# A change to a kernel

A Trainium2 kernel in Tile for eight cores. Each change is traced through the code before it is run; then its result is given, and at the end why.

## The inputs

From the reference program:

~~~python
D_MODEL = 1024
BATCH = 1
SEQ = 1024
DEPTH = 2
CHUNK = 64
Q_BLOCK = 128
A_HEADS = 8
A_HEAD_DIM = 64
A_WIDTH = A_HEADS * A_HEAD_DIM
IDX_HEADS = 8
IDX_DIM = 64
TOPK_MAX = 256
B_WIDTH = 512
B_GROUPS = 8
SHORT_CONV = 3
C_WIDTH = 512
POOL_WINDOWS = (2, 4, 8, 16)
C_GROUPS = len(POOL_WINDOWS)
C_GROUP_DIM = C_WIDTH // C_GROUPS
D_HEADS = 8
D_NOPE = 64
D_ROPE = 32
D_V = 64
Q_LORA = 384
KV_LORA = 256
ROPE_BASE = 10000.0
D_FF = 2816
FFN_CONV = 3
LN_EPS = 1e-5
RMS_EPS = 1e-6
DN_ALPHA = (2 * DEPTH) ** 0.25
DN_BETA = (8 * DEPTH) ** -0.25
NEG = -1e30
EVEN_SIZES = (A_WIDTH, A_WIDTH, A_WIDTH, IDX_HEADS * IDX_DIM, IDX_DIM, IDX_HEADS,
              B_WIDTH, B_WIDTH, B_WIDTH)
EVEN_IN = sum(EVEN_SIZES)
EVEN_OUT = A_WIDTH + B_WIDTH
ODD_SIZES = (C_WIDTH, Q_LORA, KV_LORA, D_ROPE)
ODD_IN = sum(ODD_SIZES)
ODD_OUT = C_WIDTH + D_HEADS * D_V
N_EVEN = (DEPTH + 1) // 2
N_ODD = DEPTH // 2
kernel_name = "hybrid_streaming_dsa_shortconv_pool_mla"
~~~

The reference program's inputs, by name, type and shape, before any split over the cores:

~~~text
x: bfloat16 [1, 1024, 1024]
c: bfloat16 [1, 1024]
ada_w: bfloat16 [2, 1024, 6144]
ada_b: bfloat16 [2, 6144]
ln_mix_g: bfloat16 [2, 1024]
ln_mix_b: bfloat16 [2, 1024]
ln_ffn_g: bfloat16 [2, 1024]
ln_ffn_b: bfloat16 [2, 1024]
ev_w_in: bfloat16 [1, 1024, 3656]
ev_conv_w: bfloat16 [1, 3, 512]
ev_w_out: bfloat16 [1, 1024, 1024]
od_w_in: bfloat16 [1, 1024, 1184]
pool_w: bfloat16 [1, 4, 128, 128]
pool_scale: bfloat16 [1, 512]
q_norm_g: bfloat16 [1, 384]
w_uq: bfloat16 [1, 384, 768]
kv_norm_g: bfloat16 [1, 256]
w_ukv: bfloat16 [1, 256, 1024]
od_w_out: bfloat16 [1, 1024, 1024]
ffn_w_up: bfloat16 [2, 1024, 5632]
ffn_conv_w: bfloat16 [2, 3, 5632]
ffn_w_down: bfloat16 [2, 2816, 1024]
~~~

## The kernel

This version passes the check below. Parts that the changes do not touch are left out, as marked.

~~~python
import numpy as np
import ml_dtypes
from concourse import mybir
import concourse.bass as bass
from concourse.replica_groups import get_cc_xor_peer_info
AF = mybir.ActivationFunctionType
OP = mybir.AluOpType
AX = mybir.AxisListType
BF = mybir.dt.bfloat16
F16 = mybir.dt.float16
F32 = mybir.dt.float32
I16 = mybir.dt.int16
G8 = [list(range(8))]
BF2, F162 = "bf16 over two banks", "fp16 over two banks"
ALL8 = ("core_a", "core_b", "hbm")
ALPHA = 4 ** 0.25
NEG = -1e30
LN_EPS = 1e-5
RMS_EPS = 1e-6
QS = 96 ** -0.5
def input_shard_spec():
    return {
        "c": (None, ALL8),
        "ada_w": (None, ALL8, None),
        "w_uq": (None, None, ALL8),
        "w_ukv": (None, None, ALL8),
    }
def _tables():
# ... lines 29 to 44 left out
    for g, w in enumerate((2, 4, 8, 16)):
        for r in range(8):
            for i in range(128):
                tt = r * 128 + i
                cnt = min(tt + 1, w)
                for s in range(max(0, tt + 1 - w), tt + 1):
                    if s >= r * 128:
                        band[r, s - r * 128, g, i] += 1.0 / cnt
                    else:
                        halo[r, (r - 1) * 16 + s - (r * 128 - 16), g, i] += 1.0 / cnt
                band[r, i, g, i] -= 1.0
# ... lines 56 to 59 left out
    t["dmask"] = m.astype(bf)
    t["eye"] = np.eye(128).astype(bf)
    nf = np.ones((8, 128, 1), np.float32)
    nf[0] = 0
    t["notfirst"] = nf
    return t
def kernel(tc, ins, outs):
    nc = tc.nc
    V, A, P, T, SY = nc.vector, nc.scalar, nc.gpsimd, nc.tensor, nc.sync
    tabs = {n: nc.inline_tensor(a, name="tab_" + n) for n, a in _tables().items()}
    pid = nc.sync.partition_id()
    def tab(n):
        return tabs[n][bass.ds(pid, 1)].rearrange("o p ... -> (o p) ...")
    import contextlib
    es = contextlib.ExitStack()
    with es:
# ... lines 76 to 81 left out
        def phase(name):
            phs.close()
            ph[0] = phs.enter_context(tc.sbuf_pool(name=name, bufs=1, reuse_waits="tile"))
        def W(shape, name):
            return wp.tile([128] + shape, BF, name=name, tag="W", bufs=11)
        phase("m0")
        pp = es.enter_context(tc.psum_pool(name="pp", bufs=1))
        dp = es.enter_context(tc.tile_pool(name="dr", bufs=1, space=bass.MemoryType.DRAM))
        cnt = [0]
        def big(dt=F32):
            cnt[0] += 1
            if dt in (BF2, F162):
                return pp.tile([128, 2048], BF if dt == BF2 else F16, name=f"big{cnt[0]}", tag="big", bufs=3)
            return pp.tile([128, 1024], dt, name=f"big{cnt[0]}", tag="big", bufs=3)
        def sm(shape=(128, 512), dt=F32):
            cnt[0] += 1
            return pp.tile(list(shape), dt, name=f"sm{cnt[0]}", tag="sm", bufs=2)
        def ptile(shape, dt, name):
            return per.tile(shape, dt, name=name)
        def mtile(shape, dt, name):
            return ph[0].tile(shape, dt, name=name)
        def mt2(shape, dt, tag, bufs=2):
            cnt[0] += 1
            return ph[0].tile(shape, dt, name=f"{tag}{cnt[0]}", tag=tag, bufs=bufs)
        def wtile(shape, dt, tag, bufs=2):
            cnt[0] += 1
            return wk.tile(shape, dt, name=f"{tag}{cnt[0]}", tag=tag, bufs=bufs)
        gate_on = [None]
        def gated(inst):
            gate_on[0] = inst
        def load(dst, src):
            d = SY.dma_start(out=dst, in_=src)
            if gate_on[0] is not None:
                tc.add_manual_dep(d.ins, gate_on[0].ins.name, mybir.DependencyInfo(mybir.DependencyClass.Sync, mybir.DependencyReason.DATA), reason="pace prefetch")
                gate_on[0] = None
            return d
        class Group:
            def __init__(self, outs_):
                self.es = contextlib.ExitStack()
                self.cc = self.es.enter_context(tc.collective(replica_groups=G8, shared_outs=outs_, sems=len(outs_)))
                self.n = 0
            def send(self, out_ap, in_ap, pat, mode):
                r = self.cc.sems[self.n]
                self.n += 1
                inc = self.cc.remote_dma_broadcast_einops(out_ap, in_ap, remote_sem=r, **{mode: pat})
                self.cc.wait_inc(r, inc, acquire=[out_ap])
            def close(self):
                self.es.close()
        AG = ("R p f -> S p R f", "repeat")
# ... lines 131 to 139 left out
        eyeb = ptile([128, 128], BF, "eyeb")
        P.dma_start(out=eyeb[:], in_=tabs["eye"][:])
        eye = ptile([128, 128], F16, "eye")
        V.tensor_copy(eye[:], eyeb[:])
        x_t = ptile([128, 1024], BF, "x_t")
        SY.dma_start(out=x_t[:], in_=ins["x"][0][bass.ds(pid * 128, 128), :])
# ... lines 146 to 153 left out
        def load_small():
            for i, n in enumerate(("ln_mix_g", "ln_mix_b", "ln_ffn_g", "ln_ffn_b")):
                SY.dma_start(out=smB[16 * i:16 * i + 16], in_=ins[n].rearrange("l (b p) -> (l b) p", p=128))
            SY.dma_start(out=smB[64:68], in_=ins["pool_scale"].rearrange("l (b p) -> (l b) p", p=128))
            SY.dma_start(out=smB[68:71], in_=ins["q_norm_g"].rearrange("l (b p) -> (l b) p", p=128))
            SY.dma_start(out=smB[71:73], in_=ins["kv_norm_g"].rearrange("l (b p) -> (l b) p", p=128))
            SY.dma_start(out=smB[73:85], in_=ins["ev_conv_w"][0].rearrange("t (b p) -> (t b) p", p=128))
            for j in range(3):
                SY.dma_start(out=smB[85 + 12 * j:97 + 12 * j], in_=cw[:, bass.ds(fs_sy + 128 * j, 128)])
        wv = ins["ev_w_in"][0].rearrange("(k p) n -> p k n", p=128)
        wcols = {}
        def ld_win(a, b):
            t = W([8, b - a], f"win{a}")
            load(t[:], wv[:, :, a:b])
            wcols[a] = (t, b)
# ... lines 169 to 174 left out
        nf = ptile([128, 1], F32, "nf")
        negd = mtile([128, 1024], F16, "negd")
        def ld_wout(src, name):
            sv_ = src.rearrange("(k p) n -> p k n", p=128)
            ts = []
            for hf in range(2):
                t = W([8, 512], f"{name}{hf}")
                load(t[:], sv_[:, :, hf * 512:(hf + 1) * 512])
                ts.append(t)
            return ts
        def wslice(k, col, ncol):
            a = max(c for c in wcols if c <= col)
            t, b = wcols[a]
            assert col + ncol <= b
            return t[:, k, col - a:col - a + ncol]
# ... lines 190 to 192 left out
        V.tensor_copy(cond[:, 0:1], cond32[:])
        V.tensor_tensor(out=cond[:, 1:2], in0=cond32[:], in1=cond[:, 0:1], op=OP.subtract)
        mp = sm((128, 16, 2))
        for b in range(16):
            T.matmul(mp[:, b, :], ada0[:, b * 128:(b + 1) * 128], cond[:], start=True, stop=True)
        mpart = mtile([128, 16], F32, "mpart")
        V.tensor_reduce(out=mpart[:], in_=mp[:], op=OP.add, axis=AX.X)
        mall = mtile([128, 8, 16], F32, "mall")
        mall2 = mtile([128, 8, 80], F32, "mall2")
        kiT = mtile([128, 8, 2, 128], F16, "kiT")
        kT = mtile([128, 8, 4, 128], F16, "kT")
        vall = mtile([128, 8, 512], F16, "vall")
        kiT_f = kiT[:].rearrange("p r a f -> p r (a f)")
        kT_f = kT[:].rearrange("p r b f -> p r (b f)")
        g0 = Group([mall[:], kiT_f, kT_f, vall[:], mall2[:]])
        g0.send(mall[:], mpart[:], *AG)
        ptA = sm((128, 96), BF)
        T.transpose(ptA[:], smA[:], eyeb[0:96, 0:96])
        adab = ptile([128, 96], F32, "adab")
        V.tensor_copy(adab[:], ptA[:])
        mod = ptile([128, 96], F32, "mod")
        addv = ptile([128, 8, 3], F32, "addv")
        mulv = ptile([128, 8, 3], F32, "mulv")
        needv = ptile([128, 3], F32, "needv")
        thr3 = ptile([128, 3], F32, "thr3")
        thr3b = ptile([128, 3], F32, "thr3b")
        for i, v in enumerate((-16384.0, 16384.0, 0.5)):
            P.memset(thr3[:, i:i + 1], v)
        P.memset(needv[:, 0:2], 256.0)
        P.memset(needv[:, 2:3], -512.0)
        for it in range(8):
            q_ = 4.0 ** (7 - it)
            P.memset(mulv[:, it, 0:2], q_)
            P.memset(mulv[:, it, 2:3], -q_)
            for i, v in enumerate((-0.75, -2.25, 1.5) if it < 7 else (-1.0, 0.0, 0.0)):
                P.memset(addv[:, it, i:i + 1], v * q_)
        i8 = ptile([128, 8], F32, "i8")
        P.iota(i8[:], pattern=[[1, 8]], base=1, channel_multiplier=0, allow_small_or_imprecise_dtypes=True)
        def keep_warm(n, w=None):
            d = big()
            for _ in range(n):
                T.matmul(d[0:(128 if w is None else 1), 0:512], eye[:] if w is None else w, eye[:].rearrange("p (o f) -> p o f", o=1).broadcast_to([128, 4, 128]), start=True, stop=True)
        px = [big(BF), big(BF)]
        pxo = lambda k: px[k // 4][:, (k % 4) * 128:(k % 4 + 1) * 128]
        for k in range(8):
            T.transpose(pxo(k), x_t[:, k * 128:(k + 1) * 128], eyeb[:])
        pxh = sm((128, 8, 2), BF)
        for k in range(8):
            T.transpose(pxh[:, k, :], x_h[:, k * 128:(k + 1) * 128], eyeb[0:2, 0:2])
        keep_warm(8)
        mred = V.tensor_reduce(out=mod[:, 0:16], in_=mall[:].rearrange("p r j -> p j r"), op=OP.add, axis=AX.X)
        V.tensor_tensor(out=mod[:, 0:16], in0=mod[:, 0:16], in1=adab[:, 0:16], op=OP.add)
        V.tensor_scalar(out=mod[:, 8:16], in0=mod[:, 8:16], scalar1=1.0, scalar2=None, op0=OP.add)
        gated(mred)
        load(adm[:], tab("adm"))
        load_small()
        ld_win(512, 1024)
        ld_win(1024, 1536)
        hT0 = mtile([128, 8, 130], F16, "hT0")
        h32 = mt2([128, 8, 128], F32, "rel")
        hlo = mtile([128, 8, 128], F16, "hlo")
        for k in range(4):
            A.activation(h32[:, k, :], pxo(k), AF.Identity, bias=mod[:, k:k + 1], scale=mod[:, 8 + k:9 + k])
        for k in range(4, 8):
            V.tensor_scalar(out=h32[:, k, :], in0=pxo(k), scalar1=mod[:, 8 + k:9 + k], scalar2=mod[:, k:k + 1], op0=OP.mult, op1=OP.add)
        V.tensor_copy(hT0[:, 4:8, 2:130], h32[:, 4:8, :])
        A.activation(hT0[:, 0:4, 2:130], h32[:, 0:4, :], AF.Copy)
        for g in (1, 0):
            s4 = slice(4 * g, 4 * g + 4)
            V.tensor_tensor(out=hlo[:, s4, :], in0=h32[:, s4, :], in1=hT0[:, s4, 2:130], op=OP.subtract)
        xh = mtile([128, 8, 2], F32, "xh")
        A.activation(xh[:], pxh[:], AF.Copy)
        def evac(i, dst, src, scale=None):
            if i % 2 == 0:
                if scale is None:
                    A.activation(dst, src, AF.Copy)
                else:
                    A.activation(dst, src, AF.Copy, scale=scale)
            else:
                if scale is None:
                    V.tensor_copy(dst, src)
                else:
                    V.tensor_scalar(out=dst, in0=src, scalar1=scale, scalar2=None, op0=OP.mult)
        def projT(ps, col, ncol, n0=2, n1=130):
            for k in range(8):
                T.matmul(ps, wslice(k, col, ncol), hT0[:, k, n0:n1], start=(k == 0), stop=(k == 7))
        def projI(ps, col, ncol):
            for i, hx in enumerate((hT0[:, :, 2:130], hlo)):
                for k in range(8):
                    T.matmul(ps, wki[:, k, col:col + ncol], hx[:, k, :], start=(i + k == 0), stop=(i == 1 and k == 7))
        kimine = mtile([128, 2, 128], F16, "kimine")
        pk = sm((128, 128))
        projI(pk[:], 512, 128)
        A.activation(kimine[:, 0, :], pk[:], AF.Copy)
        kilo = V.tensor_tensor(out=kimine[:, 1, :], in0=pk[:], in1=kimine[:, 0, :], op=OP.subtract)
        g0.send(kiT_f, kimine[:].rearrange("p a f -> p (a f)"), *AG)
        gated(kilo)
# ... lines 290 to 295 left out
        for l_, c0 in ((0, 2048), (0, 4096), (1, 0), (1, 2048), (1, 4096)):
            t = W([2048], f"ada{l_}_{c0}")
            load(t[:], ins["ada_w"][l_][:, c0:c0 + 2048])
            ada_r.append(t)
        load(negd[:], tab("negdist"))
        w_out = ld_wout(ins["ev_w_out"][0], "wout")
        qiT = mtile([128, 2, 4, 128], F16, "qiT")
# ... lines 303 to 305 left out
        pq4 = pq[:].rearrange("p (b f) -> p b f", b=4)
        A.activation(qiT[:, 0], pq4, AF.Copy)
        V.tensor_tensor(out=qiT[:, 1], in0=pq4, in1=qiT[:, 0], op=OP.subtract)
        pw = sm((128, 8))
        for i, hx in enumerate((hT0[:, :, 2:130], hlo)):
            for k in range(8):
                T.matmul(pw[:], hx[:, k, :], wki[:, k, 640:648], start=(i + k == 0), stop=(i == 1 and k == 7))
        wi = ptile([128, 8], F32, "wi")
        V.tensor_scalar(out=wi[:], in0=pw[:], scalar1=float(8 ** -0.5 * 64 ** -0.5), scalar2=None, op0=OP.mult)
        I32 = mybir.dt.int32
        U16 = mybir.dt.uint16
# ... lines 317 to 320 left out
        for h in range(8):
            pr = big()
            po = 64 * (h % 2)
            for hf in range(2):
                r4 = slice(4 * hf, 4 * hf + 4)
                ps = pr[:, hf * 512:(hf + 1) * 512]
                qh, ql = qiT[po:po + 64, 0, h // 2, :], qiT[po:po + 64, 1, h // 2, :]
                T.matmul(ps, qh, kiT[po:po + 64, r4, 0, :], start=True, stop=False)
                T.matmul(ps, qh, kiT[po:po + 64, r4, 1, :], start=False, stop=False)
                T.matmul(ps, ql, kiT[po:po + 64, r4, 0, :], start=False, stop=True)
            rel = relp[h // 4] if h in (1, 4) else mt2([128, 1024], F32, "rel")
            A.activation(rel[:], pr[:], AF.Relu)
            if h in (1, 4):
                P.tensor_scalar(out=rel[:], in0=rel[:], scalar1=wi[:, h:h + 1], scalar2=None, op0=OP.mult)
                if h == 4:
                    P.tensor_tensor(out=rel[:], in0=rel[:], in1=relp[0][:], op=OP.add)
            else:
                V.scalar_tensor_tensor(out=sc[:], in0=rel[:], scalar=wi[:, h:h + 1], in1=(adm if h == 0 else sc)[:], op0=OP.mult, op1=OP.add)
        V.tensor_tensor(out=sc[:], in0=sc[:], in1=relp[1][:], op=OP.add)
        ptB = sm((128, 128), BF)
        T.transpose(ptB[:], smB[:], eyeb[:])
        sv = ptile([128, 128], F32, "sv")
        A.activation(sv[:], ptB[:], AF.Copy)
        kmine = mtile([128, 4, 128], F16, "kmine")
        pq = sm()
        for b in range(4):
            projT(pq[:, b * 128:(b + 1) * 128], 512 + 128 * b, 128)
        A.activation(kmine[:], pq[:].rearrange("p (b f) -> p b f", b=4), AF.Copy)
        g0.send(kT_f, kmine[:].rearrange("p b f -> p (b f)"), *AG)
        vmine = mtile([128, 512], F16, "vmine")
        pv = sm()
        for k in range(8):
            T.matmul(pv[:], hT0[:, k, 2:130], wslice(k, 1024, 512), start=(k == 0), stop=(k == 7))
        A.activation(vmine[:], pv[:], AF.Copy)
        g0.send(vall[:], vmine[:], *AG)
        srt = mt2([128, 1024], I32, "rel")
        scI = sc[:].bitcast(I32)
        V.tensor_scalar(out=srt[:], in0=scI, scalar1=31, scalar2=0x7FFFFFFF, op0=OP.arith_shift_right, op1=OP.bitwise_and)
        V.tensor_tensor(out=srt[:], in0=srt[:], in1=scI, op=OP.bitwise_xor)
        key = mtile([128, 1024], I16, "key")
        V.tensor_copy(key[:], srt[:].bitcast(I16).rearrange("p (n t) -> p n t", t=2)[:, :, 1])
        low = sc
        low_src = srt[:].bitcast(U16).rearrange("p (n t) -> p n t", t=2)[:, :, 0]
        qT = mtile([128, 4, 128], F16, "qT")
        pq = sm()
        for b in range(4):
            projT(pq[:, b * 128:(b + 1) * 128], 128 * b, 128)
        pq_q = pq
        mb = mtile([128, 1024], BF, "mb")
        cnt3 = ptile([128, 3], F32, "cnt3")
        dig = ptile([128, 1], F32, "dig")
        junk = relp[0][:].bitcast(BF)[:, 0:1024]
        def count4(it):
            A.activation(junk, key[:], AF.Sign, bias=thr3[:, 2:3], accum_out=cnt3[:, 2:3])
            for i in range(2):
                V.tensor_scalar(out=mb[:], in0=key[:], scalar1=thr3[:, i:i + 1], scalar2=0.0, op0=OP.is_ge, op1=OP.add, accum_out=cnt3[:, i:i + 1])
                if i == 0:
                    V.tensor_tensor(out=thr3b[:], in0=thr3[:], in1=addv[:, it, :], op=OP.add)
        def step4(it):
            V.scalar_tensor_tensor(out=cnt3[:], in0=cnt3[:], scalar=0.0, in1=needv[:], op0=OP.add, op1=OP.is_ge, accum_out=dig[:])
            V.scalar_tensor_tensor(out=thr3[:], in0=mulv[:, it, :], scalar=dig[:], in1=thr3b[:], op0=OP.mult, op1=OP.add)
        count4(0)
        A.activation(qT[:], pq_q[:].rearrange("p (b f) -> p b f", b=4), AF.Copy, scale=-0.125)
        step4(0)
        count4(1)
        slI = mtile([128, 8, 128], F16, "slI")
        for h in range(8):
            P.tensor_scalar(out=slI[:, h, :], in0=eye[:], scalar1=float(-2.0 ** -(h + 1)), scalar2=None, op0=OP.mult)
        ybT = mtile([128, 4, 128], F16, "ybT")
        for j in range(4):
            pb = big()
            projT(pb[:, 0:130], 2632 + 128 * j, 128, 0, 130)
            projT(pb[:, 142:270], 2120 + 128 * j, 128)
            projT(pb[:, 512:642], 3144 + 128 * j, 128, 0, 130)
            cgs = mt2([128, 130], F32, "cgs", bufs=1)
            xbs = mt2([128, 130], F32, "xbs", bufs=1)
            bgs = mt2([128, 128], F32, "bgs", bufs=1)
            A.activation(cgs[:], pb[:, 0:130], AF.Copy)
            A.activation(xbs[:], pb[:, 512:642], AF.Copy)
            A.activation(bgs[:], pb[:, 142:270], AF.Copy)
            if j in (1, 2):
                A.activation(low[:, (j - 1) * 512:j * 512], low_src[:, (j - 1) * 512:j * 512], AF.Copy, bias=1.0)
            step4(1 + 2 * j)
            if j < 3:
                count4(2 + 2 * j)
                step4(2 + 2 * j)
                count4(3 + 2 * j)
            P.tensor_tensor(out=cgs[:], in0=cgs[:], in1=xbs[:], op=OP.mult)
            P.tensor_scalar(out=cgs[:, 0:2], in0=cgs[:, 0:2], scalar1=nf[:], scalar2=None, op0=OP.mult)
            a0 = mt2([128, 128], F32, "a0", bufs=1)
            a1 = mt2([128, 128], F32, "a1", bufs=1)
            P.tensor_scalar(out=a0[:], in0=cgs[:, 0:128], scalar1=sv[:, 73 + j:74 + j], scalar2=None, op0=OP.mult)
            P.tensor_scalar(out=a1[:], in0=cgs[:, 1:129], scalar1=sv[:, 77 + j:78 + j], scalar2=None, op0=OP.mult)
            P.tensor_tensor(out=a0[:], in0=a0[:], in1=a1[:], op=OP.add)
            P.tensor_scalar(out=a1[:], in0=cgs[:, 2:130], scalar1=sv[:, 81 + j:82 + j], scalar2=None, op0=OP.mult)
            P.tensor_tensor(out=a0[:], in0=a0[:], in1=a1[:], op=OP.add)
            P.tensor_tensor(out=ybT[:, j, :], in0=a0[:], in1=bgs[:], op=OP.mult)
        mp2t = sm()
        mp2 = mp2t[:, 0:160].rearrange("p (b t) -> p b t", t=2)
        for b in range(80):
            T.matmul(mp2[:, b, :], ada_r[b // 16][:, (b % 16) * 128:(b % 16 + 1) * 128], cond[:], start=True, stop=True)
        mpart2 = mtile([128, 80], F32, "mpart2")
        thr = ptile([128, 1], F32, "thr")
        ccnt = ptile([128, 2], F32, "ccnt")
        V.tensor_reduce(out=mpart2[:], in_=mp2, op=OP.add, axis=AX.X)
        g0.send(mall2[:], mpart2[:], *AG)
        g0.close()
        admkey = float((np.array(-9e29, np.float32).view(np.int32) ^ 0x7FFFFFFF) >> 16)
        V.tensor_scalar(out=thr[:], in0=thr3[:, 0:1], scalar1=admkey, scalar2=None, op0=OP.max)
        V.tensor_scalar(out=mb[:], in0=key[:], scalar1=thr[:], scalar2=0.0, op0=OP.is_gt, op1=OP.add, accum_out=ccnt[:, 0:1])
        tok = ptile([128, 1], F16, "tok")
        V.tensor_copy(tok[:], ccnt[:, 0:1])
        tie = low
        V.scalar_tensor_tensor(out=tie[:], in0=key[:], scalar=thr[:], in1=low[:], op0=OP.is_equal, op1=OP.mult)
        m8 = ptile([128, 8], F32, "m8")
        V.max(out=m8[:], in_=tie[:])
        V.tensor_scalar(out=ccnt[:, 0:1], in0=ccnt[:, 0:1], scalar1=-1.0, scalar2=256.0, op0=OP.mult, op1=OP.add)
        V.scalar_tensor_tensor(out=m8[:], in0=i8[:], scalar=ccnt[:, 0:1], in1=m8[:], op0=OP.is_equal, op1=OP.mult, accum_out=ccnt[:, 1:2])
        V.tensor_scalar(out=ccnt[:, 1:2], in0=ccnt[:, 1:2], scalar1=0.5, scalar2=None, op0=OP.max)
        V.tensor_scalar(out=mb[:], in0=key[:], scalar1=thr[:], scalar2=-NEG, op0=OP.is_le, op1=OP.mult)
        V.scalar_tensor_tensor(out=mb[:], in0=tie[:], scalar=ccnt[:, 1:2], in1=mb[:], op0=OP.is_lt, op1=OP.mult)
        upv = ins["ffn_w_up"].rearrange("l (k p) (a f) -> l p a k f", p=128, a=2)
        def load_fw(l, alloc):
            fw = {}
            for part in (1, 0):
                fw[part] = alloc([8, 384], f"fw{l}{part}")
                load(fw[part][:], upv[l][:, part, :, bass.ds(fs_sy, 384)])
            return fw
        def load_fd(l, alloc, b0=0, b1=22):
            fd = []
            dv = ins["ffn_w_down"][l].rearrange("(b p) n -> p b n", p=128)
            for b in range(b0, b1, 4):
                e = min(b1, b + 4)
                t = alloc([e - b, 1024], f"fd{l}{b}")
                load(t[:], dv[:, b:e])
                fd.append(t)
            return fd
        mod16 = ptile([128, 96], F16, "mod16")
        GB = {}
        def modulation():
            m2a = mtile([128, 4, 80], F32, "m2a")
            P.tensor_tensor(out=m2a[:], in0=mall2[:, 0:4, :], in1=mall2[:, 4:8, :], op=OP.add)
            P.tensor_tensor(out=m2a[:, 0:2, :], in0=m2a[:, 0:2, :], in1=m2a[:, 2:4, :], op=OP.add)
            gated(P.tensor_tensor(out=mod[:, 16:96], in0=m2a[:, 0, :], in1=m2a[:, 1, :], op=OP.add))
            fw = load_fw(0, W)
            fd = load_fd(0, W)
            P.tensor_tensor(out=mod[:, 16:96], in0=mod[:, 16:96], in1=adab[:, 16:96], op=OP.add)
            P.tensor_copy(mod16[:], mod[:])
            for i, (sc_c, sh_c, g_c, b_c) in enumerate(((32, 24, 0, 16), (56, 48, 32, 48), (80, 72, 8, 24))):
                gb = ptile([128, 16], F32, f"gb{i}")
                P.tensor_scalar(out=gb[:, 8:16], in0=mod[:, sc_c:sc_c + 8], scalar1=1.0, scalar2=None, op0=OP.add)
                P.tensor_tensor(out=gb[:, 0:8], in0=gb[:, 8:16], in1=sv[:, g_c:g_c + 8], op=OP.mult)
                P.tensor_tensor(out=gb[:, 8:16], in0=gb[:, 8:16], in1=sv[:, b_c:b_c + 8], op=OP.mult)
                P.tensor_tensor(out=gb[:, 8:16], in0=gb[:, 8:16], in1=mod[:, sh_c:sh_c + 8], op=OP.add)
                GB[i] = gb
            return fw, fd
        def gate_half(gate, i, h, pg):
            gc = (16, 40, 64, 88)[i]
            for k in range(4):
                c_ = gc + 4 * h + k
                T.matmul(pg[:, k * 128:(k + 1) * 128], mod16[:, c_:c_ + 1].broadcast_to([128, 128]), eye[:], start=True, stop=True)
            A.activation(gate[:, 512 * h:512 * h + 512], pg, AF.Identity, bias=1.0)
        def gate_tile():
            return wtile([128, 1024], F16, "gate", bufs=2)
        def make_gate(i):
            gate = gate_tile()
            for h in range(2):
                gate_half(gate, i, h, big()[:, 0:512])
            return gate
        def fold(E, t, gate, h=None, ks=None):
            ap = t[:] if ks is None else t[:, ks, :]
            n, w = ap.shape[1], ap.shape[2]
            g_ = gate[:] if h is None else gate[:, 512 * h:512 * h + 512]
            return E.tensor_tensor(out=ap.bitcast(F16), in0=ap, in1=g_.rearrange("p (o f) -> p o f", o=1).broadcast_to([128, n, w]), op=OP.mult)
        def add_scaled(ys, r, first, hfs=(0, 1)):
            for hf in hfs:
                for i, e_ in enumerate(ea):
                    T.matmul(ys[hf], e_[:], r[:, hf * 512:(hf + 1) * 512], start=first and i == 0, stop=False)
        ea = []
        for i_ in range(2):
            e_ = ptile([128, 128], F16, f"ea{i_}")
            a_hi = float(np.float16(ALPHA))
            P.tensor_scalar(out=e_[:], in0=eye[:], scalar1=a_hi if i_ == 0 else ALPHA - a_hi, scalar2=None, op0=OP.mult)
            ea.append(e_)
        py = sm()
        rsum = ptile([128, 16], F32, "rsum")
        def qk(h):
            po = 64 * (h % 2)
            pl = pls[h % 2]
            for hf in range(2):
                T.matmul(pl[:, hf * 512:(hf + 1) * 512], slI[:, h, :], negd[:, hf * 512:(hf + 1) * 512], start=True, stop=False)
            for hf in range(2):
                T.matmul(pl[:, hf * 512:(hf + 1) * 512], qT[po:po + 64, h // 2, :], kT[po:po + 64, 4 * hf:4 * hf + 4, h // 2, :], start=False, stop=True)
            return pl
        def soft(h, pl):
            lm = mt2([128, 1024], F32, "rel")
            mx = wtile([128, 1], F32, "mx")
            V.tensor_tensor_reduce(out=lm[:], in0=pl[:], in1=mb[:], scale=1.0, scalar=3e38, op0=OP.add, op1=OP.min, accum_out=mx[:])
            pe = relp[0][:].bitcast(F16)[:, h % 2 * 1024:h % 2 * 1024 + 1024]
            A.activation(pe[:], lm[:], AF.Exp, bias=mx[:], scale=-1.0, accum_out=rsum[:, h:h + 1])
            return pe
        def tr_(h, pe):
            pt = ptb
            for b in range(8):
                T.transpose(pt[:, b * 128:(b + 1) * 128], pe[:, b * 128:(b + 1) * 128], eye[:])
            pts = relp[1][:].bitcast(F16)[:, h % 2 * 1024:h % 2 * 1024 + 1024]
            V.tensor_copy(pts[:], pt[:])
            return pts
        def pv_(h, pts):
            for b in range(8):
                T.matmul(py[:, h * 64:(h + 1) * 64], pts[:, b * 128:(b + 1) * 128], vall[:, b, h * 64:(h + 1) * 64], start=(b == 0), stop=(b == 7))
        def out_proj(w, lhs, ys, first, last, hfs=(0, 1)):
            for hf in hfs:
                for i, (kk, l) in enumerate(lhs):
                    T.matmul(ys[hf], l, w[hf][:, kk, :], start=(first and i == 0), stop=(last and i == len(lhs) - 1))
        pls = [big(), big()]
        ptw = big()
        ptb = ptw[:].bitcast(F16)[:, 0:1024]
        for h in range(2):
            qk(h)
        for _ in range(12):
            T.matmul(ptw[0:1, 0:512], tok[:], eye[:].rearrange("p (o f) -> p o f", o=1).broadcast_to([128, 4, 128]), start=True, stop=True)
        pes, ptss = {}, {}
        for h in range(8):
            pes[h] = soft(h, pls[h % 2])
            if h >= 1:
                ptss[h - 1] = tr_(h - 1, pes[h - 1])
            if h < 6:
                qk(h + 2)
            if h >= 2:
                pv_(h - 2, ptss[h - 2])
            if h == 1:
                fw, fd = modulation()
                gate0 = wtile([128, 1024], F32, "lnt", bufs=1)
            if h in (1, 2):
                hf = h - 1
                gate_half(gate0, 0, hf, mp2t[:])
                fold(P, w_out[hf], gate0, hf, slice(4, 8))
                fold(P, w_out[hf], gate0, hf, slice(0, 4))
                w_out[hf] = w_out[hf][:].bitcast(F16)
        V.reciprocal(rsum[:, 8:16], rsum[:, 0:8])
        ys = [sm()[:], big()[:, 0:512]]
        yb_ = [(4 + j, ybT[:, j, :]) for j in range(4)]
        out_proj(w_out, yb_, ys, True, False, (0,))
        ptss[7] = tr_(7, pes[7])
        pv_(6, ptss[6])
        out_proj(w_out, yb_, ys, True, False, (1,))
        pv_(7, ptss[7])
        add_scaled(ys, x_t, False)
        ya = mtile([128, 512], F16, "ya")
        V.tensor_tensor(out=ya[:].rearrange("p (h f) -> p h f", h=8), in0=py[:].rearrange("p (h f) -> p h f", h=8), in1=rsum[:, 8:16].rearrange("p (h o) -> p h o", o=1).broadcast_to([128, 8, 64]), op=OP.mult)
        pt = big(F16)
        for b in range(4):
            T.transpose(pt[:, b * 128:(b + 1) * 128], ya[:, b * 128:(b + 1) * 128], eye[:])
        yaT = mtile([128, 4, 128], F16, "yaT")
        V.tensor_copy(yaT[:], pt[:, 0:512].rearrange("p (b f) -> p b f", b=4))
        out_proj(w_out, [(b, yaT[:, b, :]) for b in range(4)], ys, False, True)
        negh = ptile([128, 1], F32, "negh")
        V.memset(negh[:], -0.5)
        def ln_stats(ys, t=None):
            st = wtile([128, 2, 6], F32, "lnst")
            for h in range(2):
                V.bn_stats(out=st[:, h, :], in_=ys[h])
                if t is not None:
                    A.activation(t[:, 512 * h:512 * h + 512], ys[h], AF.Copy)
            mv = wtile([128, 2], F32, "lnmv")
            V.bn_aggr(out=mv[:], in_=st[:])
            V.tensor_scalar(out=mv[:, 1:2], in0=mv[:, 1:2], scalar1=LN_EPS, scalar2=None, op0=OP.add)
            P.tensor_tensor(out=mv[:, 1:2], in0=mv[:, 1:2], in1=negh[:], op=OP.pow)
            return mv
        def lnorm(ys, out_bf):
            t = wtile([128, 1024], F32, "lnt", bufs=1)
            mv = ln_stats(ys, t)
            for h in range(2):
                hs = slice(512 * h, 512 * h + 512)
                V.tensor_scalar(out=out_bf[:, hs], in0=t[:, hs], scalar1=mv[:, 0:1], scalar2=mv[:, 1:2], op0=OP.subtract, op1=OP.mult)
            return t, mv
        def rowvec(name, l):
            r = wtile([128, 1024], BF, "row", bufs=2)
            P.dma_start(out=r[:], in_=ins[name][l:l + 1, :].broadcast_to([128, 1024]))
            return r
        def rows(kind, l):
            return rowvec(f"ln_{kind}_g", l), rowvec(f"ln_{kind}_b", l)
        def new_resid(t, mv, g, b):
            am = wtile([128, 2], F32, "am")
            V.tensor_scalar(out=am[:, 0:1], in0=mv[:, 1:2], scalar1=ALPHA, scalar2=None, op0=OP.mult)
            V.scalar_tensor_tensor(out=am[:, 1:2], in0=mv[:, 0:1], scalar=-1.0, in1=am[:, 0:1], op0=OP.mult, op1=OP.mult)
            A.activation(t[:], t[:], AF.Identity, scale=am[:, 0:1], bias=am[:, 1:2])
            V.tensor_tensor(out=t[:], in0=t[:], in1=g[:], op=OP.mult)
            A.activation(warm[:], am[:, 0:1], AF.Silu)
        def split_hi(t):
            A.activation(rh[:], t[:], AF.Copy)
        def split_lo(t):
            P.tensor_tensor(out=rl[:], in0=t[:], in1=rh[:], op=OP.subtract)
        def add_resid(ys, hfs=(0, 1)):
            for hf in hfs:
                for r_ in (rh, rl):
                    T.matmul(ys[hf], eye[:], r_[:, hf * 512:(hf + 1) * 512], start=False, stop=False)
        def to_hT(n_bf, gb, hT):
            for g in range(2):
                pab = (big(F16), big(F16)) if g == 0 else (sm((128, 256), F16), sm((128, 256), F16))
                for i in range(4):
                    k = 4 * g + i
                    T.transpose(pab[i % 2][:, (i // 2) * 128:(i // 2 + 1) * 128], n_bf[:, k * 128:(k + 1) * 128], eye[:])
                for i in range(4):
                    k = 4 * g + i
                    src = pab[i % 2][:, (i // 2) * 128:(i // 2 + 1) * 128]
                    if i % 2 == 0:
                        A.activation(hT[:, k, :], src, AF.Identity, bias=gb[:, 8 + k:9 + k], scale=gb[:, k:k + 1])
                    else:
                        V.tensor_scalar(out=hT[:, k, :], in0=src, scalar1=gb[:, k:k + 1], scalar2=gb[:, 8 + k:9 + k], op0=OP.mult, op1=OP.add)
        def ffn(l, hT, fw, fd, gate, t, b_row, after_send, prefetch, prefetch2, pre_fw, pre_fd):
            hAll = [ph[0].tile([128, 8, 2, 128], F16, name=f"hAll{l}_{i}", tag=f"hAll{i}") for i in range(4)]
            actg = [ph[0].tile([128, 8, 128], F16, name=f"actg{l}_{j}", tag=f"actg{j}") for j in range(3)]
# ... lines 635 to 646 left out
            ys = [sm()[:], sm()[:]]
            add_scaled(ys, b_row, True)
            fmm = [None]
            def up(pu, part, j, ks):
                for k in ks:
                    for hf in range(2):
                        m = T.matmul(pu[:, hf * 512:(hf + 1) * 512], fw[part][:, k, j * 128:(j + 1) * 128], hAll[k // 2][:, 4 * hf:4 * hf + 4, k % 2, :], start=(k == 0), stop=(k == 7))
                        if k == 4 and fmm[0] is None:
                            fmm[0] = m
            def conv(pu, part, j):
                base = 85 + 12 * j + 6 * l + part
                acc = ph[0].tile([128, 1024], F32, name=f"acc{l}{part}{j}", tag=f"acc{part}", bufs=2)
                if part == 1 and j == 0:
                    raw = ph[0].tile([128, 1024], F32, name=f"raw{l}", tag="sg", bufs=1)
                    A.activation(raw[:], pu[:], AF.Copy)
                    pu = raw
                A.activation(acc[:], pu[:], AF.Copy, scale=sv[:, base + 4:base + 5])
                V.scalar_tensor_tensor(out=acc[:, 1:1024], in0=pu[:, 0:1023], scalar=sv[:, base + 2:base + 3], in1=acc[:, 1:1024], op0=OP.mult, op1=OP.add)
                V.scalar_tensor_tensor(out=acc[:, 2:1024], in0=pu[:, 0:1022], scalar=sv[:, base:base + 1], in1=acc[:, 2:1024], op0=OP.mult, op1=OP.add)
                return acc
            def down(j):
                for hf in range(2):
                    for R in range(8 if j == 2 else 7):
                        blk = 3 * R + j if R < 7 else 21
                        T.matmul(ys[hf], actg[j][:, R, :], fd[blk // 4][:, blk % 4, hf * 512:(hf + 1) * 512], start=False, stop=(j == 2 and R == 7))
            pus = {}
            order = [(part, j) for j in range(3) for part in (1, 0)]
# ... lines 674 to 682 left out
            for i, pj in enumerate(order[:5]):
# ... lines 684 to 688 left out
                if part == 0:
                    act = ph[0].tile([128, 8, 128], F16, name=f"act{l}{j}", tag="act", bufs=2)
                    af = act[:].rearrange("p r f -> p (r f)")
                    sg = ph[0].tile([128, 1024], F32, name=f"sg{l}{j}", tag="sg", bufs=1)
# ... lines 693 to 698 left out
            acc = ph[0].tile([128, 1024], F32, name=f"acc{l}last", tag="acc0", bufs=2)
            act = ph[0].tile([128, 8, 128], F16, name=f"act{l}2", tag="act", bufs=2)
            af = act[:].rearrange("p r f -> p (r f)")
            sg = ph[0].tile([128, 1024], F32, name=f"sg{l}2", tag="sg", bufs=1)
# ... lines 703 to 708 left out
            for hf in range(2):
                pre_ = A.activation(acc[:, 512 * hf:512 * hf + 512], ph2[hf][:, 0:512], AF.Copy, scale=sv[:, base + 4:base + 5])
            pre_fd(pre_)
            A.activation(sg[:], accs[(1, 2)][:], AF.Silu)
# ... lines 713 to 733 left out
        rh = w2.tile([128, 1024], F16, name="rh")
        rl = w2.tile([128, 1024], F16, name="rl")
        def W2(shape, name):
            return w2.tile([128] + shape, BF, name=name, tag="W2", bufs=4)
# ... lines 738 to 763 left out
        def pre_fw(inst):
            gated(inst)
            M1["fw"] = load_fw(1, W2)
        def pre_fd(inst):
            gated(inst)
            M1["fd"] = load_fd(1, W2, 0, 4)
        rw = rows("mix", 0)
        def pre_m1b(inst):
            gated(inst)
            M1["o_out"] = ld_wout(ins["od_w_out"][0], "oout")
# ... lines 774 to 786 left out
        def oproj(ps, c0, c1):
            for k in range(8):
                T.matmul(ps, hT[:, k, :], ocols[c0][:, k, :], start=(k == 0), stop=(k == 7))
        V.tensor_scalar(out=uq[:, :, 96:112], in0=uq[:, :, 80:96], scalar1=-1.0, scalar2=None, op0=OP.mult)
# ... lines 791 to 807 left out
        uta = dp.tile([8, 16, 512], F16, name="uta")
# ... lines 809 to 811 left out
        def rms(i, ps, n):
            A.activation(sqj[:, 0:n], ps[:, 0:n], AF.Square, scale=n ** -0.5, accum_out=ssq[:, i:i + 1])
            P.tensor_scalar(out=ssq[:, 2 + i:3 + i], in0=ssq[:, i:i + 1], scalar1=RMS_EPS, scalar2=None, op0=OP.add)
            P.tensor_tensor(out=ssq[:, 2 + i:3 + i], in0=ssq[:, 2 + i:3 + i], in1=negh[:], op=OP.pow)
        def lat_out(blocks, pt):
            for i, b in enumerate(blocks):
                src = pt[:, i * 128:(i + 1) * 128]
                if b == 5:
                    V.tensor_copy(latT[:, 5, :], src)
                else:
                    V.tensor_scalar(out=latT[:, b, :], in0=src, scalar1=sv[:, 68 + b:69 + b], scalar2=None, op0=OP.mult)
        rms(0, pkv, 256)
        rms(1, pql, 384)
        V.tensor_copy(krs[:], pkv[:, 256:288])
        V.tensor_tensor(out=kra[:], in0=krs[:], in1=krt[:, 0:32], op=OP.mult)
        V.tensor_tensor(out=krb[:, 0:16], in0=krs[:, 16:32], in1=krt[:, 32:48], op=OP.mult)
        V.tensor_tensor(out=krb[:, 16:32], in0=krs[:, 0:16], in1=krt[:, 48:64], op=OP.mult)
        V.tensor_tensor(out=lat[:, 704:736], in0=kra[:], in1=krb[:], op=OP.add)
        V.tensor_tensor(out=lat[:, 736:768], in0=kra[:], in1=krb[:], op=OP.add)
        V.tensor_scalar(out=lat[:, 384:640], in0=pkv[:, 0:256], scalar1=ssq[:, 2:3], scalar2=None, op0=OP.mult)
        pt = big(F16)
        for i, b in enumerate((5, 3, 4)):
            T.transpose(pt[:, i * 128:(i + 1) * 128], lat[:, b * 128:(b + 1) * 128], eye[:])
        A.activation(lat[:, 0:384], pql[:], AF.Copy, scale=ssq[:, 3:4])
        g_, b_ = rw
        am = wtile([128, 2], F32, "am")
        V.tensor_scalar(out=am[:, 0:1], in0=mv[:, 1:2], scalar1=ALPHA, scalar2=None, op0=OP.mult)
        V.scalar_tensor_tensor(out=am[:, 1:2], in0=mv[:, 0:1], scalar=-1.0, in1=am[:, 0:1], op0=OP.mult, op1=OP.mult)
        A.activation(t[:], t[:], AF.Identity, scale=am[:, 0:1], bias=am[:, 1:2])
        A.activation(warm[:], warm[:], AF.Exp)
        lat_out((5, 3, 4), pt)
        fold(V, o_out[0], gate, 0, slice(4, 8))
        g1.send(kvA_f, latT[:, 3:6].rearrange("p k f -> p (k f)"), *AG)
        pt = big(F16)
        for b in range(3):
            T.transpose(pt[:, b * 128:(b + 1) * 128], lat[:, b * 128:(b + 1) * 128], eye[:])
        lat_out((0, 1, 2), pt)
        g1.send(qA_f, latT[:, 0:3].rearrange("p k f -> p (k f)"), *AG)
        fold(V, o_out[1], gate, 1)
        o_out = [o_[:].bitcast(F16) for o_ in o_out]
        P.tensor_tensor(out=t[:], in0=t[:], in1=g_[:], op=OP.mult)
        pu = sm()
        oproj(pu[:], 0, 512)
        u_bf = mtile([128, 512], F16, "u_bf")
        A.activation(u_bf[:], pu[:], AF.Copy)
        split_hi(t)
        utd = dp.tile([16, 512], F16, name="utd")
        P.dma_start(out=utd[:], in_=u_bf[112:128, :])
# ... lines 860 to 863 left out
        for hf in range(2):
# ... lines 865 to 869 left out
        V.tensor_copy(kvA[0:64, 0:4, 2, :], pkn[0:64, 0:512].rearrange("p (r f) -> p r f", r=4))
        A.activation(kvA[0:64, 4:8, 2, :], pkn[0:64, 512:1024].rearrange("p (r f) -> p r f", r=4), AF.Copy)
        pqd = big()
        qTd = mtile([128, 1024], F16, "qTd")
        for hf in (0, 1):
# ... lines 875 to 880 left out
        for hf in (0, 1):
            V.tensor_tensor(out=qTd[:, hf * 512:(hf + 1) * 512], in0=pqd[:, hf * 512:(hf + 1) * 512], in1=qrt[:, hf * 512:(hf + 1) * 512], op=OP.mult)
        A.activation(vd[:], pvd[:].rearrange("p (r f) -> p r f", r=8), AF.Copy)
        fw, fd = M1["fw"], M1["fd"] + load_fd(1, W2, 4, 8) + load_fd(1, W, 8, 16)
        po_ = sm()
        yd = mtile([128, 8, 64], F16, "yd")
        dsum = ptile([128, 16], F32, "dsum")
        def mqk(blocks):
            pl = big()
            for g, i in enumerate(blocks):
                n, o = 128 * (i + 1), 512 * g
                for h0 in range(0, n, 512):
                    h1 = min(n, h0 + 512)
                    last = h1 == n
                    T.matmul(pl[:, o + h0:o + h1], qTd[:, i * 128:(i + 1) * 128], kTd[:, h0 // 128:h1 // 128, :], start=True, stop=not last)
                    if last:
                        T.matmul(pl[:, o + n - 128:o + n], eye[:], dmask[:], start=False, stop=True)
            return pl
        def msoft(blocks, pl):
            pe = mt2([128, 1024], F16, "pe")
            mxs = []
            for g, i in enumerate(blocks):
                mx = wtile([128, 1], F32, "mx")
                V.tensor_reduce(out=mx[:], in_=pl[:, 512 * g:512 * g + 128 * (i + 1)], op=OP.max, axis=AX.X, negate=True)
                mxs.append(mx)
            o = 0
            for g, i in enumerate(blocks):
                n = 128 * (i + 1)
                A.activation(pe[:, o:o + n], pl[:, 512 * g:512 * g + n], AF.Exp, bias=mxs[g][:], accum_out=dsum[:, i:i + 1])
                o += n
            return pe
        def mtr(blocks, pe):
            c = sum(i + 1 for i in blocks)
            pt = big(F16)
            for b in range(c):
                T.transpose(pt[:, b * 128:(b + 1) * 128], pe[:, b * 128:(b + 1) * 128], eye[:])
            pts = mt2([128, 1024], F16, "pts")
            V.tensor_copy(pts[:, 0:c * 128], pt[:, 0:c * 128])
            return pts
        def mpv(blocks, pts):
            o = 0
            for i in blocks:
                for b in range(i + 1):
                    T.matmul(po_[:, i * 64:(i + 1) * 64], pts[:, (o + b) * 128:(o + b + 1) * 128], vd[:, b, :], start=(b == 0), stop=(b == i))
                o += i + 1
        mo = [(2,), (5,), (7,), (6,), (4,), (3,), (1, 0)]
        pl = mqk(mo[0])
        pes, ptss = {}, {}
        for n_ in range(9):
            if n_ < 7:
                pes[n_] = msoft(mo[n_], pl)
            if n_ < 6:
                pl = mqk(mo[n_ + 1])
            if 1 <= n_ < 8:
                ptss[n_ - 1] = mtr(mo[n_ - 1], pes[n_ - 1])
            if n_ >= 2:
                mpv(mo[n_ - 2], ptss[n_ - 2])
            if n_ == 2:
                pb = sm()
                for g in range(4):
                    gs = slice(g * 128, (g + 1) * 128)
                    T.matmul(pb[:, gs], u_bf[:, gs], band[:, g, :], start=True, stop=False)
                    T.matmul(pb[:, gs], utl[:, gs], halo[:, g, :], start=False, stop=True)
                pld = mtile([128, 4, 128], F16, "pld")
                A.activation(pld[:], pb[:].rearrange("p (g f) -> p g f", g=4), AF.Copy)
            if n_ == 3:
                pm = sm()
                for g in range(4):
                    T.matmul(pm[:, g * 128:(g + 1) * 128], plw[:, g, :], pld[:, g, :], start=True, stop=True)
                ycT = mtile([128, 4, 128], F16, "ycT")
                yc_ = [(g, ycT[:, g, :]) for g in range(4)]
# ... lines 952 to 967 left out
        V.tensor_tensor(out=yd[:], in0=po_[:].rearrange("p (r f) -> p r f", r=8), in1=dsum[:, 8:16].rearrange("p (r o) -> p r o", o=1).broadcast_to([128, 8, 64]), op=OP.mult)
# ... lines 969 to 971 left out
        pt = big(F16)
# ... lines 973 to 984 left out
        def after1():
            new_resid(t, mv, *rw)
        fin_rows = []
        def final_rows(inst):
            fin_rows.extend([rowvec("ln_ffn_g", 1), rowvec("ln_ffn_b", 1)])
            for o in oall:
                P.memset(o[:], 0.0)
# ... lines 992 to 996 left out
        V.scalar_tensor_tensor(out=nm[:], in0=mv[:, 0:1], scalar=-1.0, in1=mv[:, 1:2], op0=OP.mult, op1=OP.mult)
# ... lines 998 to 1025 left out
~~~

## The check

Each version is built for the chip and then run in the instruction-level simulator with its race detector on. The run must end, and the outputs must be finite and agree with the reference within bounds. A version can fail by a data race, a semaphore race, a deadlock, NaN or inf, wrong values, a read of memory that it has not written, or a refusal by the build. The simulator fills memory that was never written with NaN and refuses most reads of bytes that still belong to an earlier tile. Tile gives a tile its slot at its first write; tiles of one tag take their slots in the order in which the code first writes them, while other ready work may be reordered; a deadlock over slots is found when the kernel is built. The race detector takes semaphore waits and drains, with what follows from them, as order. Queue order serves between TensorE's matmuls and transposes, except in the row-tile case below; on another engine it does not order a compute instruction's write after an earlier compute instruction's read, whatever the distance. It also counts as data races, when nothing orders them, two engines on one PSUM bank and 32-partition quadrant, reads included; two matmuls from different row tiles of one tiling mode into one bank and quadrant; and two Pool instructions in which different Q7 cores both read or both write the same 16 partitions, the cores being counted from each operand's start partition. A wait on an engine's compute instruction covers its earlier compute instructions. Most reads of SBUF or PSUM bytes last written under another tensor's name are refused, padding included.

## Change 1, to the kernel above

~~~diff
--- before.py
+++ after.py
@@ -226,6 +226,9 @@
             P.memset(mulv[:, it, 2:3], -q_)
             for i, v in enumerate((-0.75, -2.25, 1.5) if it < 7 else (-1.0, 0.0, 0.0)):
                 P.memset(addv[:, it, i:i + 1], v * q_)
+        qsc = ptile([128, 4], F32, "qsc")
+        for h in range(8):
+            P.memset(qsc[64 * (h % 2):64 * (h % 2) + 64, h // 2:h // 2 + 1], -0.125 * 2.0 ** (h + 1))
         i8 = ptile([128, 8], F32, "i8")
         P.iota(i8[:], pattern=[[1, 8]], base=1, channel_multiplier=0, allow_small_or_imprecise_dtypes=True)
         def keep_warm(n, w=None):
@@ -380,12 +383,10 @@
             V.scalar_tensor_tensor(out=cnt3[:], in0=cnt3[:], scalar=0.0, in1=needv[:], op0=OP.add, op1=OP.is_ge, accum_out=dig[:])
             V.scalar_tensor_tensor(out=thr3[:], in0=mulv[:, it, :], scalar=dig[:], in1=thr3b[:], op0=OP.mult, op1=OP.add)
         count4(0)
-        A.activation(qT[:], pq_q[:].rearrange("p (b f) -> p b f", b=4), AF.Copy, scale=-0.125)
+        for b in range(4):
+            A.activation(qT[:, b, :], pq_q[:, b * 128:(b + 1) * 128], AF.Copy, scale=qsc[:, b:b + 1])
         step4(0)
         count4(1)
-        slI = mtile([128, 8, 128], F16, "slI")
-        for h in range(8):
-            P.tensor_scalar(out=slI[:, h, :], in0=eye[:], scalar1=float(-2.0 ** -(h + 1)), scalar2=None, op0=OP.mult)
         ybT = mtile([128, 4, 128], F16, "ybT")
         for j in range(4):
             pb = big()
@@ -439,6 +440,8 @@
         V.tensor_scalar(out=ccnt[:, 1:2], in0=ccnt[:, 1:2], scalar1=0.5, scalar2=None, op0=OP.max)
         V.tensor_scalar(out=mb[:], in0=key[:], scalar1=thr[:], scalar2=-NEG, op0=OP.is_le, op1=OP.mult)
         V.scalar_tensor_tensor(out=mb[:], in0=tie[:], scalar=ccnt[:, 1:2], in1=mb[:], op0=OP.is_lt, op1=OP.mult)
+        far = tie
+        V.tensor_tensor(out=far[:], in0=mb[:], in1=negd[:], op=OP.subtract)
         upv = ins["ffn_w_up"].rearrange("l (k p) (a f) -> l p a k f", p=128, a=2)
         def load_fw(l, alloc):
             fw = {}
@@ -508,23 +511,26 @@
             po = 64 * (h % 2)
             pl = pls[h % 2]
             for hf in range(2):
-                T.matmul(pl[:, hf * 512:(hf + 1) * 512], slI[:, h, :], negd[:, hf * 512:(hf + 1) * 512], start=True, stop=False)
-            for hf in range(2):
-                T.matmul(pl[:, hf * 512:(hf + 1) * 512], qT[po:po + 64, h // 2, :], kT[po:po + 64, 4 * hf:4 * hf + 4, h // 2, :], start=False, stop=True)
+                T.matmul(pl[:, hf * 512:(hf + 1) * 512], qT[po:po + 64, h // 2, :], kT[po:po + 64, 4 * hf:4 * hf + 4, h // 2, :], start=True, stop=True)
             return pl
         def soft(h, pl):
             lm = mt2([128, 1024], F32, "rel")
             mx = wtile([128, 1], F32, "mx")
-            V.tensor_tensor_reduce(out=lm[:], in0=pl[:], in1=mb[:], scale=1.0, scalar=3e38, op0=OP.add, op1=OP.min, accum_out=mx[:])
+            V.tensor_tensor_reduce(out=lm[:], in0=pl[:], in1=far[:], scale=2.0 ** -(h + 1), scalar=3e38, op0=OP.add, op1=OP.min, accum_out=mx[:])
             pe = relp[0][:].bitcast(F16)[:, h % 2 * 1024:h % 2 * 1024 + 1024]
             A.activation(pe[:], lm[:], AF.Exp, bias=mx[:], scale=-1.0, accum_out=rsum[:, h:h + 1])
             return pe
         def tr_(h, pe):
-            pt = ptb
+            sp = 3 <= h < 7
+            pt2 = mp2t[:].bitcast(F16)
             for b in range(8):
-                T.transpose(pt[:, b * 128:(b + 1) * 128], pe[:, b * 128:(b + 1) * 128], eye[:])
+                T.transpose(pt2[:, (b - 5) * 128:(b - 4) * 128] if sp and b >= 5 else ptb[:, b * 128:(b + 1) * 128], pe[:, b * 128:(b + 1) * 128], eye[:])
             pts = relp[1][:].bitcast(F16)[:, h % 2 * 1024:h % 2 * 1024 + 1024]
-            V.tensor_copy(pts[:], pt[:])
+            if sp:
+                V.tensor_copy(pts[:, 0:640], ptb[:, 0:640])
+                A.activation(pts[:, 640:1024], pt2[:, 0:384], AF.Copy)
+            else:
+                V.tensor_copy(pts[:], ptb[:])
             return pts
         def pv_(h, pts):
             for b in range(8):
~~~

### Trace

1. The diff, in order.
 - Hunk 1: new `qsc` [128,4] F32, written by eight `P.memset` calls on 64 partitions each, placed between the `addv` memsets and `P.iota(i8)`.
 - Hunk 2: `qT` is written by four ScalarE ops with a per-partition scale. `slI` and its eight Pool ops go.
 - Hunk 3: `far = tie`, the `sc` buffer, gets `mb - negd`.
 - Hunk 4: `qk` loses the `slI` matmuls and starts on the q·k matmul. `soft` uses `far` with `scale=2.0 ** -(h + 1)`. `tr_` for h = 3..6 puts blocks 5..7 into `mp2t` (tag "sm") and evacuates them on ScalarE.

2. Arithmetic. Before, lm = -0.125·q·k - 2^-(h+1)·negd + mb. Now pl = -0.125·2^(h+1)·q·k and far = mb - negd; scaling their sum by 2^-(h+1) restores the first two terms. The masked term falls from 1e30 to 1e30/256, about 4e27, at h = 7. Against a row minimum of ordinary size its exponential is still 0. This uses scale as a multiplier on the op0 result; the earlier value 1.0 does not show its place, and the Trainium skill does not say. Powers of two cost no fp16 mantissa. At h = 7 the factor is 32, so q would have to exceed about 2000 to overflow fp16.

3. Does `qsc` index match `qT`? Head h sits at `po = 64 * (h % 2)`, block `h // 2`. The memsets write rows 64·(h%2).. and column h//2: h = 0 gives rows 0-63 of column 0, h = 1 rows 64-127 of column 0, h = 7 rows 64-127 of column 3. All 128×4 values are written before ScalarE reads `scale=qsc[:, b:b + 1]`. A per-partition scale operand is legal, and `conv` has the same form. The indexing agrees.

4. Is `far` safe over `tie`? The last reader of `tie` is the preceding `V.scalar_tensor_tensor(... in0=tie[:] ...)`. Tile tracks that write after read and inserts the wait. `low = sc` and `tie = low` make it one tensor under one name. `negd` was loaded before, as the old `qk` also needed it. The allocation of `sc` is left out. Its bitcast to I32 over 1024 columns shows a 4-byte element, so distances up to 1023 beside 0 or 1e30 lose nothing that matters. In `soft` only `pl` is in PSUM, which meets the one-PSUM-input rule.

5. `qk` PSUM. Each half is 512 F32 = 2048 bytes, one bank, now with `start=True, stop=True`; nothing is left to accumulate. K is 64, so even heads use rows 0-63 and odd heads rows 64-127. Do two row tiles meet in one bank? `pls[h % 2]` keeps h = 0, 2, 4, 6 in one tile and the odd heads in the other. A later head in the same tile also waits for `soft`'s read. No bank receives both row tiles.

6. `tr_` on `mp2t`. "big" takes 3 × 2 banks and "sm" 2 × 1, in all 8. `mp2t` and `py` hold the two "sm" slots. `gate_half(..., mp2t[:])` runs at loop h = 1 and 2. The first split, `tr_(3)`, comes at loop h = 4, after the gate's ScalarE reads. Blocks 5, 6, 7 go to F16 columns 0:128, 128:256, 256:384, or 768 bytes of one bank, and exactly 0:384 is read. Blocks 0..4 fill `ptb` 0:640 and exactly 0:640 is read. `tr_(2)` and `tr_(7)` use all eight blocks of `ptb`.

7. Do VectorE and ScalarE collide there? `ptb` lies in `ptw`'s first bank and `pt2` in the `mp2t` bank, so the two evacuations touch different banks. Next-head transposes wait on both reads through Tile's tracking. The F16 transpose output matches its input dtype. Could `ys = [sm()[:], ...]` deadlock? Its first write follows the loop; the last `mp2t` access is `tr_(6)` at loop h = 7, which depends on nothing later. `py` keeps the other slot. The slots close.

8. Added Pool instructions and their neighbours. The preceding one is `P.memset(addv[:, it, i:i + 1], v * q_)`, start partition 0, 128 partitions: cores 4..7 write partitions 64..127. Next, `qsc` h = 0 starts at 0: cores 0..3 write 0..63, agreeing with the full-width ones. Then h = 1 starts at partition 64. Counted from the operand's start, as the check counts, core 0 writes 64..79, core 1 writes 80..95, core 2 writes 96..111 and core 3 writes 112..127.

9. Is the h = 1 memset ordered with the `addv` one? Core 4 wrote 64..79 for `addv`; core 0 writes 64..79 for `qsc`. These are different cores writing the same 16 partitions, which the check counts as a data race without asking for the same bytes. Queue order does not help: the Trainium skill's GPSIMD page says consecutive Pool instructions are no barrier between the Q7 cores, and each core starts its next share when its own is done. A semaphore wait is needed.

10. Does some line supply that wait? `addv` and `qsc` are different tiles, and the `qsc` slices are disjoint, so no data dependency links them. The constants between have no input from another engine. At the far end h = 7 (core 0 on 64..79) is followed by `P.iota(i8[:], ...)`, where core 4 writes 64..79 and again shares no tile. No printed line orders either pair. Every Pool compute instruction printed in the kernel before starts at partition 0, so the pairing is new. Whether Tile adds a wait for this case on its own is not shown.

11. Removing the `slI` Pool ops takes away only their wait on `eye` and PE's wait on them; `qk` still waits on `qT` and `kT`. That raises nothing further.

12. Weighing. Arithmetic, slots and PSUM banks hold up. The one place not closed by a line is the odd-h `qsc` memset at start partition 64, between full-width Pool writes with no dependency. It comes early in the program and would be met first, on any schedule that keeps these neighbours close. The forecast is a data race, with the doubt that Tile may order such Pool pairs unseen.

Verdict before the run: it fails with a data race (chance of passing: 36 in 100).

### Result

The version passed the check.

## Why change 1 passed

A near version deadlocked:

~~~text
concourse.bass_interp.DeadlockException: Deadlock detected!
Tile sm77_1207 (needed by I-1209, InstMatmult from kernel.py::541) is waiting for a slot of tag 'sm' of pool 'pp' (bufs=2); all of that tag's slots are held by sm55_869, sm56_974.
If the tiles on a line above must be live at the same time, raise bufs= for their tag or give some of them another tag.
Core 0, ins I-1210, InstMatmult from kernel.py::541 deadlocked waiting for instruction I-1209, InstMatmult from kernel.py::541 to start in instruction I-1210
Core 0, ins I-1211, InstMatmult from kernel.py::541 deadlocked waiting for instruction I-1210, InstMatmult from kernel.py::541 to start in instruction I-1211
[cut]
~~~

From that version to this one:

~~~diff
--- before.py
+++ after.py
@@ -522,5 +522,5 @@
             return pe
         def tr_(h, pe):
-            sp = h >= 3
+            sp = 3 <= h < 7
             pt2 = mp2t[:].bitcast(F16)
             for b in range(8):
~~~

The easiest place to break was the tail of the attention loop, where `mp2t` now serves a second purpose. The tag "sm" has `bufs=2`; `mp2t` and `py` hold both slots, and `py` is needed beyond the loop.

After the loop, `out_proj(w_out, yb_, ys, True, False, (0,))` first writes `sm()` of `ys`, and only later comes `ptss[7] = tr_(7, pes[7])`. With `sp = h >= 3`, `tr_(7)` would transpose into `mp2t` after that first write, on the same TensorE stream. `mp2t` cannot be released until then, while the matmul before it waits for the slot.

The near version's message says this: `sm77_1207`, needed by the matmul I-1209, waits while `sm55_869` and `sm56_974` hold the tag. Counting the names that `cnt` numbers gives `ys[0]`, `mp2t` and `py`: `mp2t` and `py` have consecutive numbers, and then `pls` and `ptw` take three, the eight `soft` calls sixteen and `gate0` one, which makes `ys[0]` number 77. Line 541 of the near version is the matmul in `out_proj`. It came from the build, so no program existed.

`sp = 3 <= h < 7` sends `tr_(7)` wholly to `ptb`. The last access to `mp2t` is then `tr_(6)`, in the last trip of the loop, before `ys` is written. The deciding rule comes from the message and the code: one of a tag's slots must be free before the first write that needs it.

On a chip. No chip run of this version is shown, and a pass in the simulator leaves that open.

The trace in hindsight. Steps 8 to 10 hold for the printed lines; the false step is step 12, which took an order that is not printed for one that is not there. Step 9 says the check counts the pair "without asking for the same bytes", and the forecast rested on that plus a missing wait. The partition arithmetic is right: core 0 writes 64..79 for odd `qsc` heads and core 4 does for `addv`. No race was reported. As stated, the check asks only for the same 16 partitions, so the pass means that the built program orders the pair; the printed code does not show by what.

What was visible beforehand is that `qsc` and `addv` are separate tiles, the `qsc` slices are disjoint, and `qsc` is read only by ScalarE, behind Tile's waits. The Trainium skill's GPSIMD page says that a Pool read of partitions another core wrote can be stale; these memsets read nothing, but the check counts two writes as well, so that does not clear them. Step 10 admitted that Tile's ordering was unseen, yet step 12 still ranked the pair as the failure.

Step 7 closed the real risk correctly. The trace forecast no second fault; the passing version keeps the flagged memsets.

To carry over. When a change gives a PSUM tile another use late in a loop, and that use cannot be reordered (its engine keeps the written order, or it depends on the later write), check that its last access is written before the first write that needs its slot, that is, of a later tile of that tag that finds no other slot free, including calls placed after the loop.
